# A change to a kernel

A Trainium2 kernel in Tile for eight cores. Each change is traced through the code before it is run; then its result is given, and at the end why.

## The inputs

From the reference program:

~~~python
D_MODEL = 1024
BATCH = 1
SEQ = 4096
DEPTH = 1
CHUNK = 64
N_MIXERS = 2
N_POOL_LAYERS = (DEPTH + N_MIXERS - 1) // N_MIXERS
N_GLA_LAYERS = DEPTH // N_MIXERS
POOL_WIDTH = D_MODEL
POOL_WINDOWS = (2, 4, 8, 16)
POOL_GROUPS = len(POOL_WINDOWS)
POOL_GROUP_DIM = POOL_WIDTH // POOL_GROUPS
GLA_HEADS = 4
GLA_KEY_WIDTH = D_MODEL // 2
GLA_VALUE_WIDTH = D_MODEL
GLA_HEAD_K = GLA_KEY_WIDTH // GLA_HEADS
GLA_HEAD_V = GLA_VALUE_WIDTH // GLA_HEADS
GLA_GATE_RANK = 16
GLA_GATE_NORMALIZER = 16.0
GLA_IN_WIDTH = 2 * GLA_KEY_WIDTH + 2 * GLA_VALUE_WIDTH + GLA_GATE_RANK
RMS_EPS = 1e-6
kernel_name = "hybrid_pool_gla_streaming_trunk"
_drawn_inputs = setup_float32
def setup_float32(seed: int = 0) -> dict:
    key = jax.random.key(0)
    ks = jax.random.split(key, 16)
    nrm = jax.random.normal
    f32 = jnp.float32
    NP, NG = N_POOL_LAYERS, N_GLA_LAYERS
    return {
        "x": nrm(ks[0], (BATCH, SEQ, D_MODEL), f32),
        "norm_w": 1.0 + 0.02 * nrm(ks[1], (DEPTH, D_MODEL), f32),
        "pool_in_w": nrm(ks[2], (NP, D_MODEL, 2 * POOL_WIDTH), f32) * D_MODEL ** -0.5,
        "pool_group_w": nrm(ks[3], (NP, POOL_GROUPS, POOL_GROUP_DIM, POOL_GROUP_DIM), f32) * POOL_GROUP_DIM ** -0.5,
        "pool_group_b": 0.02 * nrm(ks[4], (NP, POOL_GROUPS, POOL_GROUP_DIM), f32),
        "pool_scale": 1.0 + 0.1 * nrm(ks[5], (NP, POOL_WIDTH), f32),
        "pool_out_w": nrm(ks[6], (NP, POOL_WIDTH, D_MODEL), f32) * POOL_WIDTH ** -0.5,
        "gla_in_w": nrm(ks[7], (NG, D_MODEL, GLA_IN_WIDTH), f32) * D_MODEL ** -0.5,
        "gla_gk_w": nrm(ks[8], (NG, GLA_GATE_RANK, GLA_KEY_WIDTH), f32) * GLA_GATE_RANK ** -0.5,
        "gla_gk_b": 0.02 * nrm(ks[9], (NG, GLA_KEY_WIDTH), f32),
        "gla_head_norm_w": 1.0 + 0.02 * nrm(ks[10], (NG, GLA_HEAD_V), f32),
        "gla_out_w": nrm(ks[11], (NG, GLA_VALUE_WIDTH, D_MODEL), f32) * GLA_VALUE_WIDTH ** -0.5,
        "final_norm_w": 1.0 + 0.02 * nrm(ks[12], (D_MODEL,), f32),
    }
def setup_float32(seed=0):
    import zlib
    import numpy as np
    out = dict(_drawn_inputs(seed))
    spreads = {}
    factors = {'norm_w': 3.958, 'pool_group_b': 5.392, 'final_norm_w': 2.888}
    for name, (base, spread) in spreads.items():
        noise = np.random.default_rng([zlib.crc32(name.encode()), seed]).standard_normal(out[name].shape)
        drawn = base * np.exp(spread * noise) if base else spread * noise
        out[name] = __import__('jax').numpy.asarray(drawn.astype(out[name].dtype))
    for name, factor in factors.items():
        out[name] = (out[name] * factor).astype(out[name].dtype)
    return out
def setup_inputs():
    return {k: jnp.asarray(v).astype(jnp.bfloat16) for k, v in setup_float32(0).items()}
~~~

## The kernel

This version passes the check below.

~~~python
import numpy as np
import concourse.bass as bass
from concourse import masks, mybir
from concourse.libnrt import ArmIdentity
from concourse.replica_groups import get_dma_mask_from_physical
F32 = mybir.dt.float32
BF16 = mybir.dt.bfloat16
ACT = mybir.ActivationFunctionType
ALU = mybir.AluOpType
ENG = mybir.EngineType
WINDOWS = (2, 4, 8, 16)
EPS = 1e-6
HALO = 16
ROWS = 512
D = 1024
N_ARM = 128
LINKS = (0, 3, 1, 2)
ORDER = (6, 7, 4, 5, 2, 3, 0, 1)
def input_shard_spec():
    return {"x": (None, ("core_a", "core_b", "hbm"), None)}
def core_table():
    t = np.zeros((8, 130), np.float32)
    for c in range(8):
        t[c, 0] = 0.0 if c == 0 else 1.0
        for g, w in enumerate(WINDOWS):
            for s in range(16):
                t[c, 1 + g * 16 + s] = w / min(s + 1, w) if c == 0 else 1.0
    t[:, 65:129] = 1.0 - t[:, 1:65]
    t[:, 129] = t[:, 1] - 1.0
    return t
def mask_between(src, dst):
    return get_dma_mask_from_physical(src.rid * 8 + src.pnc, dst.rid * 8 + dst.pnc)
def kernel(tc, ins, outs):
    nc = tc.nc
    xr = ins["x"].rearrange("b (t p) d -> (b t) p d", p=128)
    dst = outs[0].rearrange("b (r t p) d -> t p (b r) d", t=4, p=128)
    in_rows = ins["pool_in_w"].rearrange("n d c -> (n d) c")
    in_w = ins["pool_in_w"].rearrange("n (k p) c -> p (n k) c", p=128)
    out_w = ins["pool_out_w"].rearrange("n (k p) c -> p (n k) c", p=128)
    g_w = ins["pool_group_w"].rearrange("n g (k p) c -> p (n g) k c", p=128)
    table = nc.inline_tensor(core_table(), name="core_table")
    where = {a.logical: a.pa for a in (ArmIdentity(k, n=N_ARM) for k in range(N_ARM))}
    with (
        tc.tile_pool(name="const", bufs=1) as cp,
        tc.tile_pool(name="work", bufs=2) as wp,
        tc.tile_pool(name="small", bufs=6) as sp,
        tc.psum_pool(name="pmm", bufs=8) as pmm,
        tc.manual_schedule(engines={ENG.PE, ENG.Activation, ENG.DVE, ENG.Pool, ENG.SP}),
    ):
        recv = cp.tile([128, 4, 7, D], BF16, name="recv")
        wf = cp.tile([128, 8, D], BF16, name="wf")
        xs = [cp.tile([128, D], BF16, name=f"x{t}") for t in range(4)]
        xh = cp.tile([HALO, D], BF16, name="xh")
        idb = cp.tile([128, 128], BF16, name="idb")
        zero = cp.tile([128, 512], BF16, name="zero")
        wg = cp.tile([128, 8, D], BF16, name="wg")
        wo = cp.tile([128, 8, D], BF16, name="wo")
        hal = wo[:HALO]
        ws = cp.tile([128, D], BF16, name="ws")
        mine = cp.tile([128, D], BF16, name="mine")
        gw = cp.tile([128, 4, 2, 256], BF16, name="gw")
        nwr = cp.tile([8, 128], BF16, name="nwr")
        gbr = cp.tile([16, 128], BF16, name="gbr")
        nw = cp.tile([128, 8], F32, name="nw")
        gbc = cp.tile([128, 16], F32, name="gbc")
        gb, sc = gbc[:, 0:8], gbc[:, 8:16]
        tab = cp.tile([128, 130], F32, name="tab")
        btab = cp.tile([128, 6, 16], F32, name="btab")
        srow = cp.tile([1, D], BF16, name="srow")
        gbs = cp.tile([128, 8], F32, name="gbs")
        fw = cp.tile([128, D], BF16, name="fw")
        fws = cp.tile([128, 512], BF16, name="fws")
        x3s = cp.tile([128, 2, 512], BF16, name="x3s")
        both = cp.tile([128, 64], F32, name="both")
        mhalf = cp.tile([128, 1], F32, name="mhalf")
        hT = cp.tile([128, 8, HALO + ROWS], BF16, name="hT")
        sg = cp.tile([128, 8, ROWS], BF16, name="sg")
        v = cp.tile([128, 8, 2 * HALO + ROWS], BF16, name="v")
        os_ = [cp.tile([128, D], BF16, name=f"o{t}") for t in range(4)]
        with tc.collective(
            replica_groups=[list(range(8))], shared_outs=[recv[:], wf[:], hal], sems=22
        ) as cc:
            nc.vector.memset(zero[:], 0.0)
            ones = sp.tile([1, 128], BF16, name="ones")
            warm = sp.tile([128, 1], BF16, name="warm")
            nc.sync.dma_start(out=xs[0][:], in_=xr[0])
            nc.scalar.dma_start(out=srow[:], in_=ins["pool_scale"][:])
            nc.scalar.activation(warm[:], zero[:, 0:1], ACT.Silu)
            nc.sync.dma_start(out=xs[1][:], in_=xr[1])
            nc.scalar.dma_start(out=nwr[:], in_=ins["norm_w"].rearrange("n (k p) -> (n k) p", p=128))
            nc.sync.dma_start(out=wg[:, :, 0:256], in_=in_w[:, :, D : D + 256])
            nc.sync.dma_start(out=xs[2][:], in_=xr[2])
            nc.sync.dma_start(out=xs[3][128 - HALO :, :], in_=xr[3, 128 - HALO :, :])
            pid = nc.sync.partition_id()
            nc.sync.dma_start(out=ws[:], in_=in_rows[bass.ds(pid * 128, 128), 0:D])
            nc.sync.dma_start(out=gw[:], in_=g_w)
            nc.sync.dma_start(out=wg[:, :, 256:512], in_=in_w[:, :, D + 256 : D + 512])
            nc.sync.dma_start(out=xs[3][: 128 - HALO, :], in_=xr[3, : 128 - HALO, :])
            for a in (512, 768):
                nc.sync.dma_start(out=wg[:, :, a : a + 256], in_=in_w[:, :, D + a : D + a + 256])
            nc.sync.dma_start(out=gbr[0:8, :], in_=ins["pool_group_b"].rearrange("n g (k p) -> (n g k) p", p=128))
            nc.sync.dma_start(out=gbr[8:16, :], in_=ins["pool_scale"].rearrange("n (k p) -> (n k) p", p=128))
            nc.sync.dma_start(out=tab[:], in_=table[bass.ds(pid, 1), :].to_broadcast([128, 130]))
            masks.make_identity(nc, idb[:])
            nc.gpsimd.memset(mhalf[:], -0.5)
            nc.gpsimd.tensor_tensor(both[:], idb[:, 0:64], idb[:, 64:128], ALU.add)
            ppid = nc.gpsimd.partition_id()
            nc.vector.memset(ones[:], 1.0)
            nc.vector.memset(v[:, :, 0 : 2 * HALO], 0.0)
            pw = pmm.tile([128, 512], F32, name="pm")
            def spin(n):
                for _ in range(n):
                    nc.tensor.matmul(pw[:], zero[:, 0:128], zero[:], start=True, stop=True)
            spin(8)
            pv = pmm.tile([128, 512], F32, name="pm")[:].bitcast(BF16).rearrange("p (k n) -> p k n", n=128)
            nc.tensor.transpose(pv[:, 0, 0:8], nwr[:], idb[:8, :8])
            spin(2)
            def divide_scale(banks):
                scb = wp.tile([128, D], F32, name="h")
                for g in range(4):
                    src = banks[g // 2][:, g % 2 * 256 : g % 2 * 256 + 256]
                    nc.scalar.activation(scb[:, g * 256 : (g + 1) * 256], src, ACT.Copy, scale=1.0 / WINDOWS[g])
                return scb
            def bias_table():
                pb = narrow()
                nc.tensor.transpose(pb[:, 0, 0:16], gbr[:], idb[:16, :16])
                nc.vector.tensor_copy(gbc[:], pb[:, 0, 0:16])
                nc.vector.tensor_tensor(gbs[:], gb, sc, ALU.mult)
                for m in range(2, 8):
                    nc.vector.tensor_scalar(
                        btab[:, m - 2], tab[:, 65 + m // 2 * 16 : 81 + m // 2 * 16], gbs[:, m : m + 1], None, ALU.mult
                    )
            def stats(src, n, split):
                ss = sp.tile([128, 2], F32, name="ss")
                ms = sp.tile([128, 1], F32, name="ms")
                junk = wp.tile([128, D], BF16, name="junk")
                if split:
                    junk2 = wp.tile([128, 512], BF16, name="junk2")
                    nc.scalar.activation(
                        junk[:n, 0:512], src[:n, 0:512], ACT.Square, scale=1.0 / 32.0, accum_out=ss[:n, 0:1]
                    )
                    nc.vector.scalar_tensor_tensor(
                        junk2[:n],
                        src[:n, 512:],
                        1.0 / 1024.0,
                        src[:n, 512:],
                        ALU.mult,
                        ALU.mult,
                        accum_out=ss[:n, 1:2],
                    )
                    nc.vector.scalar_tensor_tensor(ms[:n], ss[:n, 0:1], EPS, ss[:n, 1:2], ALU.add, ALU.add)
                else:
                    nc.scalar.activation(junk[:n], src[:n], ACT.Square, scale=1.0 / 32.0, accum_out=ss[:n, 0:1])
                    nc.vector.tensor_scalar(ms[:n], ss[:n, 0:1], EPS, None, ALU.add)
                rs = sp.tile([128, 1], F32, name="rs")
                nc.gpsimd.tensor_tensor(rs[:n], ms[:n], mhalf[:n], ALU.pow)
                return rs
            def normalize(src, rs, n, mask):
                xn = wp.tile([128, D], BF16, name="xn")
                if mask is None:
                    nc.vector.tensor_scalar(xn[:n], src[:n], rs[:n], None, ALU.mult)
                else:
                    nc.vector.tensor_scalar(xn[:n], src[:n], rs[:n], mask[:n], ALU.mult, ALU.mult)
                return xn
            def narrow():
                bank = pmm.tile([128, 512], F32, name="pm")
                return bank[:].bitcast(BF16).rearrange("p (k n) -> p k n", n=128)
            def turn(src, n, other=range(5, 8)):
                parts = (narrow(), narrow())
                for k in range(8):
                    nc.tensor.transpose(parts[k in other][:, k, :n], src[:n, k * 128 : (k + 1) * 128], idb[:n, :n])
                return parts
            def evacuate(pt, n, col, scalar=range(5, 8), vector=((0, 5),)):
                for k in scalar:
                    nc.scalar.activation(
                        hT[:, k, col : col + n], pt[k in scalar][:, k, :n], ACT.Copy, scale=nw[:, k : k + 1]
                    )
                for a, b in vector:
                    nc.vector.tensor_tensor(
                        hT[:, a:b, col : col + n],
                        pt[0][:, a:b, :n],
                        nw[:, a:b].unsqueeze(2).to_broadcast([128, b - a, n]),
                        ALU.mult,
                    )
            def gate(m, c0, n):
                pg = pmm.tile([128, 512], F32, name="pm")
                for k in range(8):
                    nc.tensor.matmul(
                        pg[:, :n],
                        wg[:, k, m * 128 : (m + 1) * 128],
                        hT[:, k, HALO + c0 : HALO + c0 + n],
                        start=k == 0,
                        stop=k == 7,
                    )
                nc.scalar.activation(sg[:, m, c0 : c0 + n], pg[:, :n], ACT.Silu)
            def fold_transpose():
                pt = turn(ws, 128, range(4, 8))
                wsT = wp.tile([128, 8, 128], BF16, name="wsT", bufs=1)
                nc.vector.tensor_copy(wsT[:, 0:4], pt[0][:, 0:4])
                nc.scalar.activation(wsT[:, 4:8], pt[1][:, 4:8], ACT.Copy)
                return wsT
            def fold_multiply(wsT, scb):
                for h in range(2):
                    pf = pmm.tile([128, 512], F32, name="pm")
                    for gg in range(2):
                        g = 2 * h + gg
                        for k in range(2):
                            nc.tensor.matmul(
                                pf[:, gg * 256 : (gg + 1) * 256],
                                wsT[:, 2 * g + k, :],
                                gw[:, g, k, :],
                                start=k == 0,
                                stop=k == 1,
                            )
                    cols = slice(h * 512, (h + 1) * 512)
                    nc.vector.tensor_tensor(mine[:, cols], pf[:], scb[:, cols], ALU.mult)
                inc = cc.remote_dma_broadcast_einops(wf[:], mine[:], remote_sem=cc.sems[1], repeat="R p f -> S p R f")
                cc.wait_inc(cc.sems[1], inc, acquire=[wf[:]])
            def give_halo():
                return cc.remote_dma_broadcast_einops(
                    hal, xs[3][128 - HALO :, :], remote_sem=cc.sems[0], repeat="R p f -> S p R f"
                )
            def take_halo():
                cc.wait_inc(cc.sems[0], halo_inc, acquire=[hal])
                nc.gpsimd.tensor_copy(xh[:].unsqueeze(1), hal[:, bass.ds((ppid + 7) % 8, 1), :])
            def load_rest():
                for a in (4, 0):
                    nc.scalar.dma_start(out=wo[:, a : a + 4, :], in_=out_w[:, a : a + 4, :])
                nc.scalar.dma_start(out=fw[:], in_=ins["final_norm_w"][:].unsqueeze(0).to_broadcast([128, D]))
                for i in range(2):
                    ps, cs = slice(64 * i, 64 * i + 64), slice(512 * i, 512 * i + 512)
                    nc.scalar.dma_start(out=x3s[ps], in_=xr[3, :, cs].rearrange("(s p) c -> p s c", s=2))
                    nc.scalar.dma_start(
                        out=fws[ps], in_=ins["final_norm_w"][cs].unsqueeze(0).to_broadcast([64, 512])
                    )
            sums, ys, zs, waiting, late = [], [], [], [], []
            def flush():
                while waiting:
                    waiting.pop(0)()
            def values(t, part, after=None):
                s0, s1 = t * 128, (t + 1) * 128
                b0 = 2 * HALO + s0
                if part == 0:
                    sums.append(wp.tile([128, 8, HALO + 128], F32, name="su"))
                    ys.append(wp.tile([128, 8, 128], BF16, name="y"))
                    zs.append(wp.tile([128, 8, 128], BF16, name="z"))
                su, y, z = sums[t], ys[t], zs[t]
                for p in range(2 * part, 2 * part + 2):
                    pair = ORDER[2 * p : 2 * p + 2]
                    g, w = pair[0] // 2, WINDOWS[pair[0] // 2]
                    ms = slice(pair[0], pair[1] + 1)
                    e0, e1 = (HALO - w if t == 0 else HALO + s0), HALO + s1
                    c0, c1 = HALO + e0, HALO + e1
                    for m in pair:
                        pv = pmm.tile([128, 512], F32, name="pm")
                        for k in range(8):
                            nc.tensor.matmul(
                                pv[:, : e1 - e0],
                                wf[:, k, m * 128 : (m + 1) * 128],
                                hT[:, k, e0:e1],
                                start=k == 0,
                                stop=k == 7,
                            )
                        nc.scalar.activation(v[:, m, c0:c1], pv[:, : e1 - e0], ACT.Copy)
                        if g:
                            nc.vector.tensor_tensor_scan(
                                su[:, m, HALO - (c1 - c0 - 128) :],
                                v[:, m, c0:c1],
                                v[:, m, c0 - w : c1 - w],
                                gbs[:, m : m + 1] if t == 0 else sums[t - 1][:, m, HALO + 127 : HALO + 128],
                                ALU.add,
                                ALU.subtract,
                            )
                        else:
                            nc.vector.scalar_tensor_tensor(
                                z[:, m, :],
                                v[:, m, b0 - 1 : c1 - 1],
                                gbs[:, m : m + 1],
                                v[:, m, b0:c1],
                                ALU.add,
                                ALU.subtract,
                            )
                        if waiting:
                            waiting.pop(0)()
                    def mix(g=g, w=w, ms=ms, c1=c1):
                        if t == 0 and g:
                            first = su[:, ms, HALO : 2 * HALO]
                            fix = tab[:, 1 + g * 16 : 17 + g * 16].unsqueeze(1).to_broadcast([128, 2, 16])
                            nc.vector.tensor_tensor(first, first, fix, ALU.mult)
                            nc.vector.tensor_tensor(first, first, btab[:, ms.start - 2 : ms.stop - 2], ALU.add)
                        elif t == 0:
                            nc.vector.scalar_tensor_tensor(
                                z[:, ms, 0:1], v[:, ms, b0 : b0 + 1], tab[:, 129:130], z[:, ms, 0:1], ALU.mult, ALU.add
                            )
                        if g:
                            nc.vector.scalar_tensor_tensor(
                                z[:, ms, :], v[:, ms, b0:c1], -float(w), su[:, ms, HALO:], ALU.mult, ALU.add
                            )
                    def product(ms=ms):
                        nc.vector.tensor_tensor(y[:, ms, :], z[:, ms, :], sg[:, ms, s0:s1], ALU.mult)
                    waiting.append(mix)
                    (waiting if t < 3 else late).append(product)
                    if after:
                        after.pop(0)()
            state = {}
            def rstd(t):
                h, hf = state[t]
                junk = wp.tile([128, D], BF16, name="junk")
                ss = sp.tile([128, 2], F32, name="ss")
                ms = sp.tile([128, 1], F32, name="ms")
                rs = sp.tile([128, 1], F32, name="rs")
                for q in range(2):
                    qs = slice(q * 512, (q + 1) * 512)
                    nc.scalar.activation(
                        junk[:, qs], h[:, qs], ACT.Square, scale=1.0 / 32.0, accum_out=ss[:, q : q + 1]
                    )
                nc.gpsimd.tensor_scalar(ms[:], ss[:, 0:1], ss[:, 1:2], EPS, ALU.add, ALU.add)
                nc.gpsimd.tensor_tensor(rs[:], ms[:], mhalf[:], ALU.pow)
                state[t] = hf, rs
            def project(t):
                po = [pmm.tile([128, 512], F32, name="pm") for _ in range(2)]
                h = wp.tile([128, D], F32, name="h")
                hf = wp.tile([128, D], BF16, name="xn")
                for part in (range(6), range(6, 8)):
                    for q in range(2):
                        qs = slice(q * 512, (q + 1) * 512)
                        for i in part:
                            k = ORDER[i]
                            nc.tensor.matmul(po[q][:], ys[t][:, k, :], wo[:, k, qs], start=i == 0, stop=i == 7)
                for q in range(2):
                    qs = slice(q * 512, (q + 1) * 512)
                    nc.vector.tensor_tensor(h[:, qs], po[q][:], xs[t][:, qs], ALU.add)
                    (nc.vector if q else nc.gpsimd).tensor_tensor(hf[:, qs], h[:, qs], fw[:, qs], ALU.mult)
                state[t] = h, hf
                rstd(t)
            def project_last():
                class Part:
                    pass
                def begin(half):
                    a = Part()
                    a.half, a.h, a.hf = half, wp.tile([128, 512], F32, name="h"), wp.tile([128, 512], BF16, name="xn")
                    a.ss = sp.tile([128, 2], F32, name="ss")
                    a.junk = wp.tile([128, 512], BF16, name="junk")
                    return a
                def multiply(a, cs, x_too, meanwhile=None):
                    a.po = pmm.tile([128, 512], F32, name="pm")
                    rows = slice(64 * a.half, 64 * a.half + 64)
                    n = cs.stop - cs.start
                    steps = [(idb[:, rows], xs[3])] * x_too + [(ys[3][:, k, rows], wo[:, k]) for k in ORDER]
                    for i, (lhsT, rhs) in enumerate(steps):
                        for q in range(2):
                            nc.tensor.matmul(
                                a.po[64 * q : 64 * q + 64, :n],
                                lhsT,
                                rhs[:, q * 512 + cs.start : q * 512 + cs.stop],
                                start=i == 0,
                                stop=i == len(steps) - 1,
                            )
                        if i == 3 and meanwhile is not None:
                            meanwhile()
                def absorb(a, cs, i, x_too):
                    src = a.po[:, : cs.stop - cs.start]
                    if not x_too:
                        nc.vector.tensor_tensor(a.h[:, cs], src, x3s[:, a.half, cs], ALU.add)
                        src = a.h[:, cs]
                    nc.scalar.activation(a.junk[:, cs], src, ACT.Square, scale=1.0 / 32.0, accum_out=a.ss[:, i : i + 1])
                    return lambda: nc.vector.tensor_tensor(a.hf[:, cs], src, fws[:, cs], ALU.mult)
                def total(a, count, after):
                    both_sums = pmm.tile([128, 512], F32, name="pm")
                    for q in range(2):
                        for i in range(count):
                            nc.tensor.matmul(
                                both_sums[64 * q : 64 * q + 64, 0:1],
                                both[:],
                                a.ss[:, i : i + 1],
                                start=i == 0,
                                stop=i == count - 1,
                            )
                    ms = sp.tile([128, 1], F32, name="ms")
                    a.rs = sp.tile([128, 1], F32, name="rs")
                    nc.vector.tensor_scalar(ms[:], both_sums[:, 0:1], EPS, None, ALU.add)
                    nc.gpsimd.tensor_tensor(a.rs[:], ms[:], mhalf[:], ALU.pow)
                    after()
                def scale(a):
                    o = os_[3][:, a.half * 512 : a.half * 512 + 512]
                    nc.scalar.activation(o[:, 0:192], a.hf[:, 0:192], ACT.Copy, scale=a.rs[:])
                    nc.vector.tensor_scalar(o[:, 192:], a.hf[:, 192:], a.rs[:], None, ALU.mult)
                    deliver(3 + a.half)
                left, right = slice(0, 256), slice(256, 512)
                a, b = begin(0), begin(1)
                multiply(a, left, False)
                absorb(a, left, 0, False)()
                multiply(a, right, True)
                last = absorb(a, right, 1, True)
                multiply(b, left, True, lambda: total(a, 2, last))
                first = absorb(b, left, 0, True)
                scale(a)
                first()
                multiply(b, right, True)
                last = absorb(b, right, 1, True)
                total(b, 2, last)
                scale(b)
            def finish(t):
                hf, rs = state[t]
                nc.vector.tensor_scalar(os_[t][:], hf[:], rs[:], None, ALU.mult)
                deliver(t)
            def deliver(n):
                t, small = min(n, 3), n >= 3
                part = slice(64 * n - 192, 64 * n - 128) if small else slice(0, 128)
                if small:
                    cols = slice(512 * n - 1536, 512 * n - 1024)
                    parcels = [
                        (os_[3][64 * q : 64 * q + 64, cols], slice(512 * q, 512 * q + 512)) for q in range(2)
                    ]
                else:
                    parcels = [(os_[t][:], slice(0, D))]
                for arm in tc.SwitchCoreId([ENG.Pool, ENG.SP], n=N_ARM):
                    r = arm.logical % 8
                    root = arm.logical - r
                    pa = where[root]
                    spread = {j: mask_between(where[root + j], pa) for j in range(8)}
                    far = {j: LINKS.index((where[root + j].pnc // 2) ^ (pa.pnc // 2)) for j in range(8)}
                    groups = ((0,), (1,), (2,), (3,))
                    pieces = [[j for j in range(1, 8) if far[j] in links] for links in groups]
                    base = 2 + 4 * n
                    if r == 0:
                        if n == 0:
                            cc.wait_entry_barrier(synchronizes=[])
                        if small:
                            nc.sync.dma_start(
                                out=dst[3, part, 0, :].rearrange("p (h c) -> h p c", h=2), in_=os_[3][:, cols]
                            )
                        else:
                            nc.sync.dma_start(out=dst[t, :, 0, :], in_=os_[t][:])
                        for i, ranks in enumerate(pieces):
                            total = sum(bin(spread[j]).count("1") for j in ranks) * len(parcels)
                            cc.wait_inc(cc.sems[base + i], total, acquire=[recv[part, t, j - 1] for j in ranks])
                            a, b = ranks[0], ranks[-1] + 1
                            for c, d in [(a, b)] if b - a == len(ranks) else [(j, j + 1) for j in ranks]:
                                nc.sync.dma_start(out=dst[t, part, c:d, :], in_=recv[part, t, c - 1 : d - 1])
                    else:
                        for i, ranks in enumerate(pieces):
                            if r in ranks:
                                for src, cs in parcels:
                                    cc.remote_dma(
                                        recv[part, t, r - 1, cs],
                                        src,
                                        remote_sem=cc.sems[base + i],
                                        pid=pa.pnc,
                                        routing_id=pa.rid,
                                        dma_engine_mask=spread[r],
                                    )
            rs0 = stats(xs[0], 128, True)
            rs1 = stats(xs[1], 128, True)
            xn0 = normalize(xs[0], rs0, 128, None)
            nc.vector.tensor_copy(nw[:], pv[:, 0, 0:8])
            first = range(4)
            pt0 = turn(xn0, 128, first)
            xn1 = normalize(xs[1], rs1, 128, None)
            evacuate(pt0, 128, HALO, first, ((4, 6), (6, 8)))
            banks = [pmm.tile([128, 512], F32, name="pm") for _ in range(2)]
            for q in range(2):
                nc.tensor.matmul(banks[q][:], ones[:], srow[:, q * 512 : (q + 1) * 512], start=True, stop=True)
            halo_inc = give_halo()
            pt1 = turn(xn1, 128)
            evacuate(pt1, 128, HALO + 128)
            rs2 = stats(xs[2], 128, True)
            for m in range(2):
                gate(m, 0, 128)
            wsT = fold_transpose()
            scb = divide_scale(banks)
            for m in range(2):
                gate(m, 128, 128)
            xn2 = normalize(xs[2], rs2, 128, None)
            fold_multiply(wsT, scb)
            pt2 = turn(xn2, 128)
            evacuate(pt2, 128, HALO + 256)
            take_halo()
            for m in (2, 3):
                gate(m, 0, 256)
            rs3 = stats(xs[3], 128, True)
            rsh = stats(xh, HALO, True)
            for m in range(4):
                gate(m, 256, 128)
            load_rest()
            xn3 = normalize(xs[3], rs3, 128, None)
            xnh = normalize(xh, rsh, HALO, tab[:, 0:1])
            pt3 = turn(xn3, 128)
            evacuate(pt3, 128, HALO + 384)
            pth = turn(xnh, HALO)
            evacuate(pth, HALO, 0)
            for m in (4, 5, 6):
                gate(m, 0, 256)
            bias_table()
            gate(7, 0, 256)
            values(0, 0)
            values(0, 1)
            values(1, 0)
            project(0)
            values(1, 1, [lambda: finish(0)])
            for m in ORDER[0:4]:
                gate(m, 256, 128)
            flush()
            project(1)
            values(2, 0, [lambda: finish(1)])
            values(2, 1)
            for m in ORDER[0:2]:
                gate(m, 384, 128)
            flush()
            project(2)
            values(3, 0, [lambda: finish(2)])
            late[0]()
            values(3, 1)
            flush()
            for p in range(1, 4):
                for m in ORDER[2 * p : 2 * p + 2]:
                    gate(m, 384, 128)
                late[p]()
            project_last()
~~~

## The check

Each version is built for the chip and then run in the instruction-level simulator with its race detector on. The run must end, and the outputs must be finite and agree with the reference within bounds. A version can fail by a data race, a semaphore race, a deadlock, NaN or inf, wrong values, a read of memory that it has not written, or a refusal by the build. The simulator fills memory that was never written with NaN and refuses most reads of bytes that still belong to an earlier tile. Tile gives a tile its slot at its first write; tiles of one tag take their slots in the order in which the code first writes them, while other ready work may be reordered; a deadlock over slots is found when the kernel is built. The race detector takes semaphore waits and drains, with what follows from them, as order. Queue order serves between TensorE's matmuls and transposes, except in the row-tile case below; on another engine it does not order a compute instruction's write after an earlier compute instruction's read, whatever the distance. It also counts as data races, when nothing orders them, two engines on one PSUM bank and 32-partition quadrant, reads included; two matmuls from different row tiles of one tiling mode into one bank and quadrant; and two Pool instructions in which different Q7 cores both read or both write the same 16 partitions, the cores being counted from each operand's start partition. A wait on an engine's compute instruction covers its earlier compute instructions. Most reads of SBUF or PSUM bytes last written under another tensor's name are refused, padding included.

## Change 1, to the kernel above

~~~diff
--- before.py
+++ after.py
@@ -296,8 +296,8 @@
                             nc.vector.scalar_tensor_tensor(
                                 z[:, ms, :], v[:, ms, b0:c1], -float(w), su[:, ms, HALO:], ALU.mult, ALU.add
                             )
-                    def product(ms=ms):
-                        nc.vector.tensor_tensor(y[:, ms, :], z[:, ms, :], sg[:, ms, s0:s1], ALU.mult)
+                    def product(ms=ms, a=0, b=128):
+                        nc.vector.tensor_tensor(y[:, ms, a:b], z[:, ms, a:b], sg[:, ms, s0 + a : s0 + b], ALU.mult)
                     waiting.append(mix)
                     (waiting if t < 3 else late).append(product)
                     if after:
@@ -392,6 +392,10 @@
                 absorb(a, left, 0, False)()
                 multiply(a, right, True)
                 last = absorb(a, right, 1, True)
+                for p in range(2, 4):
+                    for m in ORDER[2 * p : 2 * p + 2]:
+                        gate(m, 448, 64)
+                    late[p](a=64, b=128)
                 multiply(b, left, True, lambda: total(a, 2, last))
                 first = absorb(b, left, 0, True)
                 scale(a)
@@ -504,16 +508,17 @@
             project(1)
             values(2, 0, [lambda: finish(1)])
             values(2, 1)
-            for m in ORDER[0:2]:
+            for m in ORDER[0:4]:
                 gate(m, 384, 128)
             flush()
             project(2)
             values(3, 0, [lambda: finish(2)])
             late[0]()
             values(3, 1)
+            late[1]()
             flush()
-            for p in range(1, 4):
+            for p in range(2, 4):
                 for m in ORDER[2 * p : 2 * p + 2]:
-                    gate(m, 384, 128)
-                late[p]()
+                    gate(m, 384, 64)
+                late[p](a=0, b=64)
             project_last()
~~~

### Trace

**Step 1. The diff, hunk by hunk.**
- Hunk 1: `product` gains column arguments `a=0, b=128`. It touches `y`, `z` and `sg` along their last axis.
- Hunk 2: inside `project_last`, between `last = absorb(a, right, 1, True)` and `multiply(b, left, ...)`, four calls of `gate(m, 448, 64)` and two of `late[p](a=64, b=128)` are added. It touches tag `pm`, `sg`, `ys[3]` and `zs[3]`.
- Hunk 3: the gates at column 384 before `project(2)` grow from two to four. `late[1]()` moves before the last `flush()`. The closing loop runs p = 2, 3 with `gate(m, 384, 64)` and `late[p](a=0, b=64)`.

**Step 2. The signature of `product`.** Does a caller without arguments still get the old operation? `waiting.pop(0)()` passes nothing, so a=0 and b=128, giving `y[:, ms, 0:128]` and `sg[:, ms, s0:s0+128]`. For t = 1 that is 128:256, as before. For t = 3, s0 = 384: the low half reads 384:448 and the high half 448:512, within ROWS = 512. `s0` is a local of that `values` call, so the closures in `late` hold 384 even when called from `project_last`. The local names `a` and `b` there are Part objects, but the call passes keywords with integers, so no name is confused. All three operands are bf16 in SBUF starting at partition 0, so the two-input VectorE form is legal and has a single start quadrant.

**Step 3. Which gates cover `sg` at columns 384:512?** ORDER is (6,7,4,5,2,3,0,1).
- `ORDER[0:4]` gives m = 6, 7, 4, 5 with 384:512.
- The closing loop: p = 2 gives m = 2, 3; p = 3 gives m = 0, 1; each 384:448.
- Hunk 2: m = 2, 3, then 0, 1; each 448:512.

All eight m are covered once. `gate(m, 448, 64)` reads `hT[:, k, 464:528]`; hT is HALO + ROWS = 528 wide, and `evacuate(pt3, 128, HALO + 384)` wrote 400:528 for all k long before. The moved gates of m = 4, 5 read the same written columns. No gap remains.

**Step 4. Are the z bytes written when each product is traced?** `flush()` empties `waiting` before `project(2)`. Run t = 3:
- p = 0: nothing to pop; mix0 is appended, product0 goes to `late`.
- p = 1: the first m pops mix0; mix1 is appended. Then `late[0]()` reads z of m = 6, 7, which mix0 wrote.
- p = 2: the first m pops mix1; mix2 is appended.
- p = 3: the first m pops mix2; mix3 is appended, and z of m = 0, 1 is written directly by the `scalar_tensor_tensor` with g = 0.

Could `late[1]()`, now ahead of `flush()`, miss mix1? No, mix1 was popped at p = 2. Only mix3 remains for `flush()`, and with g = 0 and t = 3 it emits nothing. `late[2]` and `late[3]` follow, so their z is complete for all 128 columns.

**Step 5. Which y bytes does the projection read, and when?** Part a uses `rows` = 0:64: `ys[3][:, k, 0:64]` for every k in ORDER. Products 0 and 1 wrote 0:128 for m = 4..7; `late[2](a=0, b=64)` and `late[3](a=0, b=64)` wrote 0:64 for m = 0..3. Both `multiply(a, left)` and `multiply(a, right)` use only these. Part b uses 64:128; for m = 0..3 these are written by the hunk 2 calls, which are traced before `multiply(b, left, ...)`. No NaN filler is read.

The VectorE write to 64:128 lies beside TensorE reads of 0:64 of the same tile. The bytes are disjoint, so that pair needs no order; TensorE's later read of 64:128 is a plain read after write, for which Tile generates the semaphore. If Tile also made the write wait on part a's matmuls, those precede it without depending on it.

**Step 6. The slots of tag `pm`, bufs = 8.** The new order of tiles is A1 (a left), A2 (a right), G1..G4, B1 (b left), S1 (`both_sums`), B2, S2. A1 ends with the `absorb` addition into `a.h`. A2 stays live longer: `last` reads `src = a.po[...]`, and is called by `after()` in `total`. Could G1..S1 need A2's slot before that read? Between A2 and that read come G1, G2, G3, G4, B1 and S1: with A2 that is seven tiles, under eight, even if no gate bank were given back. In strict rotation the tile eight after A2 is S2, first written by `total(b, ...)`, after `last`. The lambda captures the variable `last`, later rebound, but it is passed by `lambda: total(a, 2, last)` and invoked at i == 3 within `multiply(b, left, ...)`, before rebinding. Also `a.po` is captured through `src`, as a value. No slot cycle follows.

In the earlier stretch the two extra gates before `project(2)` each end in their own Silu on ScalarE, so they hand back their banks without waiting on anything later.

**Step 7. Circular waits across in-order queues.**
- PE: A1, A2, G1..G4, B1 steps 0 to 3, S1, the rest of B1.
- ACT: Square of the left part, Square of A2, four Silu, Square of B1.
- DVE: the `a.h` addition, the `hf` multiplication, `late[2]`, `late[3]`, the `ms` addition, `last`.

`late[2]` needs the Silu of G1, G2; these need PE, which needs only hT and wg. B1 step 0 uses idb and xs[3]; its steps 1 to 4 use m = 6, 7, 4, 5, and the remaining ones m = 2, 3, 0, 1, after both products. S1 needs `a.ss`, written by the Squares. `last` precedes DVE's next use of B1. Every arrow points to an earlier trace position.

**Step 8. PSUM accumulation and collisions.** Does a gate of 64 columns clear another group's bits? The Trainium skill's PSUM page says `first_mm` clears the whole 2 KiB bank on the quadrants written; each `pg` has a bank to itself, and A2's group is already stopped. Its Silu reads the same 64 columns that eight matmuls wrote. The new `pg` is touched by TensorE and then ScalarE, which Tile serialises.

**Step 9. Remaining places.** `ys[3]` is still first written by `late[0]()`, so tag `y` keeps its order; `zs[3]` has no successor wanting its slot. No semaphore of `cc`, no `deliver` call and no tile size changes. Splitting the gate by columns leaves each column's sum over k unchanged, so values hold.

**Step 10. Weighing.** No fault was found. The riskiest new access is part b's read of `ys[3][:, k, 64:128]` for m = 0..3, closed by `late[p](a=64, b=128)` traced before `multiply(b, left, ...)`; the next is A2's long life across four new banks, closed by the count of seven out of eight. The version is expected to pass.

Verdict before the run: it passes the check (chance of passing: 95 in 100).

### Result

The version passed the check.

## Why change 1 passed

A near version read memory that it had not written, or went out of bounds:

~~~text
concourse.bass_interp.WorkerFailure: Worker process crashed during simulation: 1 (exit code 1), 2 (exit code 1), 3 (exit code 1), 4 (exit code 1), 5 (exit code 1), 6 (exit code 1), 7 (exit code 1), 8 (exit code 1)
Worker 1 raised RuntimeError: Attempt to read data for sbuf tensor z_1525 (id: 103) accessed memory that's potentially conflicting with
- z_619 (line 246, id: 79)
(The other workers' errors are in this exception's `raised`, and on stderr.)
~~~

From that version to this one:

~~~diff
--- before.py
+++ after.py
@@ -515,6 +515,6 @@
             values(3, 0, [lambda: finish(2)])
             late[0]()
+            values(3, 1)
             late[1]()
-            values(3, 1)
             flush()
             for p in range(2, 4):
~~~

The fragile place is the move of `late[1]()`. That product reads `z[:, ms, a:b]` for m = 4, 5, and for t = 3 those bytes are written only by the `mix` closure of p = 1, through `z[:, ms, :], v[:, ms, b0:c1], -float(w), su[:, ms, HALO:]`. `values` appends `mix` to `waiting` and does not run it. After `values(3, 0)` the list still holds that closure, because nothing pops it until a further pair begins.

In this version `values(3, 1)` comes first. At p = 2 its first m runs `waiting.pop(0)()`, so z of m = 4, 5 is written before `late[1]()` is traced.

The near version calls `late[1]()` ahead of `values(3, 1)`. The product then reads a part of `zs[3]` that nothing has written. Tag z has two slots, so `zs[3]` takes the slot of `zs[1]`; the read of `z_1525` meets bytes of `z_619`, as the message says. That these are the m = 4, 5 columns is likely, since the message names the tensors only.

The deciding rule comes from the code and the check: dependencies follow the order in which the closures are called, and most reads of bytes still belonging to an earlier tile are refused, this product's read of z among them.

On a chip. No chip run of this version is shown, and a pass in the simulator leaves that open.

The trace in hindsight. Step 4 decided it: it ran t = 3 pair by pair, found mix1 popped at p = 2, and asked whether `late[1]()`, now ahead of `flush()`, could miss it. The near version's failure is that very miss, reached by putting `late[1]()` before p = 2.

Recounted: seven `pm` tiles from A2 to S1, and S2 is the eighth after A2, as step 6 says; 464:528 ends at hT's width. Step 6's "strict rotation" and step 5's "If Tile also made the write wait" rest on assumed builder behaviour. The pass shows no deadlock in this program, but not how the builder hands out slots.

To carry over. When a deferred closure is called earlier, list what is still queued at that point and check that the closure writing its inputs has already been popped, above all where the tile reuses an earlier tile's slot.
